# Two transformer layers: latent attention, then differential attention, each with feed-forward

A Trainium2 kernel in Tile, and a series of changes to it. Each change is traced through the code, then its result is given.

The kernel runs two layers over 1024 tokens of width 1024: a latent attention with rotary parts, a feed-forward block, a differential attention and a second feed-forward block, with layer norms between. fp32 operands are split into a high and a low `F32R` tile and multiplied in three TensorE passes into PSUM tiles of tags `s`, `m`, `t` and `o`. `attention` walks 64 blocks of (head, 128 query rows): it scores `la` blocks ahead, turns the probabilities, mixes them with the values once per pair of blocks, and runs projection work from `fill` slots. In the first attention the probabilities are scaled by `PSCALE` into F16 high and low halves, transposed by DMA from `nc.sync`, and copied by ScalarE and GpSimd into `pt` tiles. Tile orders all engines by the reads and writes in the order in which the code makes them, with rotating slots per tag and a few `behind` edges.

## The inputs

The reference program's inputs, by name, type and shape:

~~~text
x: float32 [1, 1024, 1024]
mla_w_in: float32 [1, 1024, 704]
mla_g_q: float32 [1, 384]
mla_g_kv: float32 [1, 256]
mla_w_uq: float32 [1, 384, 1536]
mla_w_ukv: float32 [1, 256, 2048]
mla_w_o: float32 [1, 1024, 1024]
diff_w_in: float32 [1, 1024, 3072]
diff_lam_q1: float32 [1, 64]
diff_lam_k1: float32 [1, 64]
diff_lam_q2: float32 [1, 64]
diff_lam_k2: float32 [1, 64]
diff_g_sub: float32 [1, 128]
diff_w_o: float32 [1, 1024, 1024]
ln_mix_g: float32 [2, 1024]
ln_mix_b: float32 [2, 1024]
ffn_w_gu: float32 [2, 1024, 5632]
ffn_w_down: float32 [2, 2816, 1024]
ln_ffn_g: float32 [2, 1024]
ln_ffn_b: float32 [2, 1024]
~~~

## The kernel

This version passes the check below. Parts that the changes do not touch are left out, as marked.

~~~python
import itertools
import math
from contextlib import ExitStack
import concourse.bass as bass
import concourse.tile as tile
from concourse import mybir
from concourse._compat import with_exitstack
F32 = mybir.dt.float32
F32R = mybir.dt.float32r
F16 = mybir.dt.float16
AF = mybir.ActivationFunctionType
ALU = mybir.AluOpType
PSUM = bass.MemoryType.PSUM
DRAM = bass.MemoryType.DRAM
P = 128
S = 1024
D = 1024
NTB = S // P
KD = D // P
H = 8
RQ = 384
RKV = 256
NQ = RQ // P
NKV = RKV // P
ROPE = 64
DFF = 2816
NFF = DFF // P
ALPHA = 4.0 ** 0.25
LN_EPS = 1e-5
RMS_EPS = 1e-6
MLA_SCALE = float(192.0 ** -0.5)
LAMBDA_INIT = 0.8 - 0.6 * math.exp(-0.3)
BIGF = 3.0e38
PS_BUFS = (4, 2, 2)
PS_BUFS_A = (2, 3, 3)
PS_BUFS_A1 = (3, 3, 0, 2)
PSCALE = float(2 ** 15)
PS_BUFS_B = (3, 2, 2, 1)
LAG = 5
LINE = (
# ... lines 41 to 43 left out
LAST_ORDER = (6, 7, 4, 5, 2, 3, 0, 1)
# ... lines 45 to 77 left out
):
    nc = tc.nc
    V, A, G, T = nc.vector, nc.scalar, nc.gpsimd, nc.tensor
    cp = ctx.enter_context(tc.tile_pool(name="cp", bufs=1, side="right"))
    cst = cp.tile([P, 48], F32, tag="cst", name="cst")
    ones = cp.tile([P, P], F32R, tag="ones", name="ones")
    ident = cp.tile([P, P], F32, tag="ident", name="ident")
    cp.tile([P, 200], F32, tag="edge", name="edge")
    sp = ctx.enter_context(tc.tile_pool(name="sp", bufs=8))
    base = ctx.enter_context(tc.tile_pool(name="base", bufs=1))
    base.tile([P, 48], F32, tag="pad", name="pad")
    wp = ctx.enter_context(tc.tile_pool(name="wp", bufs=3))
    big = ctx.enter_context(tc.tile_pool(name="big", bufs=6))
    ps, ps_bufs, ps_stack = None, None, None
    def banks(name, bufs):
        nonlocal ps, ps_bufs, ps_stack
        if ps_stack is not None:
            ps_stack.close()
        ps_stack, ps_bufs = ExitStack(), bufs
        ps = ps_stack.enter_context(tc.tile_pool(name=name, bufs=1, space=PSUM, reuse_waits="tile"))
    banks("ps0", PS_BUFS_A)
    dr = ctx.enter_context(tc.tile_pool(name="dr", bufs=1, space=DRAM))
    mhalf = cst[:, 0:2]
    V.memset(mhalf, -0.5)
    mean = wp.tile([P, P], F32, tag="wr", name="mean", bufs=2)
    V.memset(mean, 1.0 / P)
    idle = ps.tile([P, 512], F32, tag="s", bufs=PS_BUFS_A[0], name="idle")
# ... lines 105 to 108 left out
    def f32(t):
        return t.bitcast(F32)
    def big_tile(name, dt=F32R):
        return big.tile([P, 2, 1024], dt, tag="big", name=name)
    def ps_s(name):
        return ps.tile([P, 512], F32, tag="s", bufs=ps_bufs[0], name=name)
    def ps_m(name):
        return ps.tile([P, 512], F32, tag="m", bufs=ps_bufs[1], name=name)
    def ps_t(name):
        return ps.tile([P, 512], F32, tag="t", bufs=ps_bufs[2], name=name)
    def ps_o(name):
        return ps.tile([P, 512], F32, tag="o", bufs=ps_bufs[3], name=name) if len(ps_bufs) > 3 else ps_m(name)
    def small(name, n=1, tag="small", bufs=22):
        return sp.tile([P, 2], F32, tag=tag, name=name, bufs=bufs)[:, :n]
    def load_w(src, cols, name, hi=None, lo=None, eng=None, raw=None, ins=False):
        if raw is None:
            raw = wp.tile([P, 1024], F32, tag="wr", bufs=2, name=f"r_{name}")
        ends["load"] = nc.sync.dma_start(raw[:, :cols], src).ins
        if hi is None:
            hi = wp.tile([P, 1024], F32R, tag="wh", name=f"h_{name}")
            lo = wp.tile([P, 1024], F32R, tag="wl", name=f"l_{name}")
# ... lines 130 to 133 left out
    def mm3(ps_out, pairs):
        n = len(pairs)
        for i, (lh, ll, rh, rl) in enumerate(pairs):
            T.matmul(ps_out, lh, rh, start=(i == 0), stop=False)
            T.matmul(ps_out, lh, rl, start=False, stop=False)
            T.matmul(ps_out, ll, rh, start=False, stop=(i == n - 1))
    def tr(ps_out, in_):
        return T.transpose(ps_out, in_, ident).ins
    def bcast_row(pool, src, n, name, tag, queue=None):
        t = pool.tile([P, n], F32, tag=tag, name=name, bufs=1)
        ends.setdefault("rows", []).append((queue or nc.gpsimd).dma_start(t, src.partition_broadcast(P)).ins)
        return t
    def behind(i, j):
        tc.add_manual_dep(
            i, j.name,
            mybir.DependencyInfo(mybir.DependencyClass.NoSync, mybir.DependencyReason.DATA),
            reason="kept in program order",
        )
    def layer_norm(z, sums, junk, y, g, b, name, dst, n=1):
        nmu, ssq, ve, rs = (
            small(f"{t}_{name}", 2, t if n > 1 else "small", 4 if n > 1 else 22) for t in ("nmu", "ssq", "ve", "rs")
# ... lines 155 to 168 left out
        for i in range(n):
            c = slice(i * D // n, (i + 1) * D // n)
            order.append(V.scalar_tensor_tensor(y[:, c], y[:, c], rs, b[:, c], ALU.mult, ALU.add).ins)
            nc.sync.dma_start(dst[:, c], y[:, c])
        ends["ln"] = order
        return squares[0].ins, centred.ins, scaled.ins
    def to_xT(y, xT, tb, name, where):
        hf, c = tb // 4, (tb % 4) * P
        for kq in range(0, KD, 4):
            pt = where[kq // 4](f"xTp_{name}_{kq}")
            for k in range(4):
                tr(pt[:, k * P:(k + 1) * P], y[:, (kq + k) * P:(kq + k + 1) * P])
            pv = pt.rearrange("p (k t) -> p k t", k=4)
            hi = xT[0][hf][:, kq:kq + 4, c:c + P]
            lo = xT[1][hf][:, kq:kq + 4, c:c + P]
            A.copy(hi, pv)
            V.tensor_tensor(lo, pv, f32(hi), ALU.subtract)
    def new_xT(pool, name):
        t = {
            (p, hf): pool.tile([P, KD, 512], F32R, tag=f"xT{p}{hf}", name=f"xT{p}{hf}_{name}")
            for hf in range(2) for p in range(2)
        }
        return [[t[p, hf] for hf in range(2)] for p in range(2)]
    ends = {}
    def softmax_block(lp, q_pass, s_bias, i, scale, name, sm=None):
# ... lines 194 to 196 left out
        l = lp.tile([P, 1024], F32, tag="l", name=f"l_{name}")
        mx = BIGF
        for b in range(nb):
            s = ps_s(f"s_{name}_{b}")
            ks = slice(b * w, (b + 1) * w)
            for j, (lh, rh) in enumerate(q_pass):
                T.matmul(s[:, :w], lh, rh[:, ks], start=(j == 0), stop=(j == len(q_pass) - 1))
            bv = s_bias[:, 896 - P * i + b * w:896 - P * i + (b + 1) * w]
            m = small(f"mx_{name}_{b}")
            V.tensor_tensor_reduce(l[:, ks], s[:, :w], bv, -scale, mx, ALU.add, ALU.min, m)
            mx = m
        whole = sm is None
        if whole:
            sm = small(f"sm_{name}")
        ends["exp"] = A.activation(l[:, :n], l[:, :n], AF.Exp, bias=mx, scale=-1.0, accum_out=sm).ins
        if not whole:
            return l
        r = small(f"r_{name}")
        V.reciprocal(r, sm)
        return l, r
    def transpose_block(ptp, pts, l, i, name):
        qc = (i % 2) * P
        for jq in range(i // 4 + 1):
            nj = min(4, i + 1 - 4 * jq)
            pt = ps_t(f"pt_{name}_{jq}")
            for jj in range(nj):
                j = 4 * jq + jj
                tr(pt[:, jj * P:(jj + 1) * P], l[:, j * P:(j + 1) * P])
            for jp in range(2 * jq, 2 * jq + (nj + 1) // 2):
                n = min(2, i + 1 - 2 * jp)
                if i % 2 == 0:
                    pts[jp] = tuple(
                        ptp.tile([P, 2, 256], F32R, tag=f"pt{c}", name=f"pt{c}_{name}_{jp}") for c in "hl"
                    )
                src = pt[:, (jp % 2) * 256:(jp % 2) * 256 + n * P].rearrange("p (j q) -> p j q", j=n)
                hv, lv = (t[:, :n, qc:qc + P] for t in pts[jp])
                ends["pth"] = A.copy(hv, src).ins
                ends["ptl"] = V.tensor_tensor(lv, src, f32(hv), ALU.subtract).ins
    def turn_by_dma(dst, src, i):
        n = 2 * (i + 1)
        t = dst.rearrange("p (n q) -> p n q", q=P)[:, :n]
        nc.sync.dma_start_transpose(t, src[:, :n * P])
        return t.rearrange("p (a j) q -> p a j q", a=2)
    def operands(ptp, pts, t, i, name):
        qc = (i % 2) * P
        for jp in range(i // 2 + 1):
            n = min(2, i + 1 - 2 * jp)
            if i % 2 == 0:
                x = ptp.tile([P, 2, 2, 256], F32R, tag="pt", name=f"pt_{name}_{jp}")
                pts[jp] = (x[:, 0], x[:, 1], x)
            dst, src = pts[jp][2][:, :, :n, qc:qc + P], t[:, :, 2 * jp:2 * jp + n]
            if jp in (1, 2):
                G.tensor_copy(dst, src)
            else:
                ends["pth"] = A.copy(dst, src).ins
    def pv_group(pts, g, v_of, name):
        po = ps_o(f"o_{name}")
        nj = 2 * g + 2
        for j in range(nj):
            hi, lo = pts[j // 2][:2]
            vh, vl = v_of(j)
            c = slice(P, 256) if j == nj - 1 else slice(0, 256)
            first, last = j == 0, j == nj - 1
            for a, b, st, sp_ in ((vh, hi, first, False), (vh, lo, False, False), (vl, hi, False, last)):
                T.matmul(po[:, c], a, b[:, j % 2, c], start=st, stop=sp_, skip_group_check=True)
        return po
    def attention(score, turn, mix, fill, la, hp, send=None):
        blocks = [(h, i) for h in range(H - 1) for i in range(NTB)] + [(H - 1, i) for i in LAST_ORDER]
        for fn in fill.get(-1, ()):
            fn()
        for b in range(la):
            score(*blocks[b])
        if send:
            send(*blocks[0])
        for b, (h, i) in enumerate(blocks):
            if send and b + 1 < len(blocks):
                send(*blocks[b + 1])
            if b and i % 2 == 0:
                mix(blocks[b - 1][0], blocks[b - 1][1] // 2)
            if b + la < len(blocks):
                with tc.high_priority(hp[0]):
                    score(*blocks[b + la])
            with tc.high_priority(hp[1]):
                turn(h, i)
            for fn in fill.get(b, ()):
                fn()
        mix(blocks[-1][0], blocks[-1][1] // 2)
    def out_proj(side, w_o, o_dram, x_src, x_dst, lng, lnb, xo):
        with tc.tile_pool(name="op0", bufs=2, side=side, reuse_waits="tile") as pool:
# ... lines 286 to 288 left out
            for h in range(H):
                dst = ()
                if h in (0, 1, 2, 3, 7):
                    t = big_tile(f"wo0_{h}")
                    dst = (t[:, 0], t[:, 1])
                elif h == 6:
                    t = pool.tile([P, 2, D], F32R, tag=f"wo{h}", name=f"wo0_{h}", bufs=1)
                    dst = (t[:, 0], t[:, 1])
                if h < H - 2:
                    wo.append(load_w(w_o[h], 1024, f"wo0_{h}", *dst))
                    continue
                raw = wp.tile([P, 1024], F32, tag="wr", bufs=2, name=f"r_wo0_{h}")
                nc.sync.dma_start(raw, w_o[h])
                wo.append(dst)
                if h == H - 2:
                    behind(A.copy(dst[0], raw).ins, ends["exp"])
                    behind(G.tensor_tensor(dst[1], raw, f32(dst[0]), ALU.subtract).ins, ends["norm"])
            prev = None
            for tb in LAST_ORDER:
                nm = f"a0_{tb}"
                of = pool.tile([P, H, P], F32, tag="of", name=f"of_{nm}", bufs=2)
                src = o_dram[tb // 2][:, :, (tb % 2) * P:(tb % 2) * P + P]
                nc.sync.dma_start(of, src.rearrange("h p q -> p h q"))
                ot = pool.tile([P, 2, D], F32R, tag="oh", name=f"oh_{nm}").rearrange("p a (h q) -> p a h q", h=H)
                oh, ol = ot[:, 0], ot[:, 1]
                first = tb == LAST_ORDER[0]
                for hs in (slice(0, 4), slice(4, 8)) if first else (slice(0, 8),):
                    i = A.copy(oh[:, hs], of[:, hs]).ins
                    j = V.tensor_tensor(ol[:, hs], of[:, hs], f32(oh[:, hs]), ALU.subtract).ins
                    if first:
                        behind(i, ends["pth"])
                        behind(j, ends["ptl"])
                if first:
                    behind(A.copy(wo[-1][0], raw).ins, i)
                    behind(V.tensor_tensor(wo[-1][1], raw, f32(wo[-1][0]), ALU.subtract).ins, j)
                zy = pool.tile([P, 2, D], F32, tag="zy", name=f"zy_{nm}")
                z, y = zy[:, 0], zy[:, 1]
                nc.sync.dma_start(z, x_src[tb * P:(tb + 1) * P, :])
                sums = small(f"sum_{nm}", 2)
                junk = []
                for nh in range(2):
# ... lines 330 to 333 left out
                    V.scalar_tensor_tensor(
                        z[:, c], z[:, c], ALPHA, m, ALU.mult, ALU.add, accum_out=sums[:, nh:nh + 1]
                    )
                if tb == LAST_ORDER[-1]:
# ... lines 338 to 343 left out
    class OutProj:
        HEADS = H - 2
        def __init__(self, side, w_dr, o_dram, o_here, x_src, x_dst, scale):
            self.st = ExitStack()
            self.pool = self.st.enter_context(tc.tile_pool(name="op1", bufs=2, side=side, reuse_waits="tile"))
# ... lines 349 to 353 left out
            for h in range(H):
                if h < self.HEADS:
                    t = self.pool.tile([P, 2, D], F32, tag=f"wo{h}", name=f"wo1_{h}", bufs=1)
# ... lines 357 to 359 left out
                else:
                    t = [wp.tile([P, D], F32, tag=f"w{p}", name=f"w{p}o1_{h}") for p in "hl"]
# ... lines 362 to 364 left out
        def turned(self, tb, after=None):
# ... lines 366 to 368 left out
            of = (wp if k < 4 else self.pool).tile(
# ... lines 370 to 373 left out
            if tb == LAST_ORDER[0]:
                hl = [wp.tile([P, D], F32R, tag=f"w{p}", name=f"o{p}_{nm}") for p in "hl"]
            else:
                if first:
                    t = self.pool.tile([P, 2, D], F32R, tag="oh", name=f"oh_{nm}", bufs=1)
# ... lines 379 to 383 left out
        def of(self, tb):
# ... lines 385 to 389 left out
            if first:
                self.z[tb] = self.pool.tile([P, D], F32, tag=f"z{tb}", name=f"z_{nm}", bufs=1)
# ... lines 392 to 397 left out
        def split(self, tb, hs, o, after=None):
            oh, ol = (t[:, hs] for t in self.oh[tb])
            i = A.activation(oh, o, AF.Copy, scale=self.scale).ins
            if after is not None:
                behind(i, after)
            V.scalar_tensor_tensor(ol, o, self.scale, f32(oh), ALU.mult, ALU.subtract)
        def product(self, tb, nh, heads, stop):
# ... lines 405 to 410 left out
            for h in heads:
                for a, w in ((oh, 0), (oh, 1), (ol, 0)):
# ... lines 413 to 415 left out
                    )
        def added(self, tb, nh, scale, last):
            z, c = self.z[tb], slice(nh * 512, nh * 512 + 512)
            kw = {"accum_out": self.sums[tb][:, nh:nh + 1]} if last else {}
            V.scalar_tensor_tensor(z[:, c], z[:, c], scale, self.m[tb, nh], ALU.mult, ALU.add, **kw)
        def early(self, tb, heads):
            for nh in range(2):
                self.product(tb, nh, heads, heads[-1] == self.HEADS - 1)
            if heads[-1] == self.HEADS - 1:
                for nh in range(2):
                    self.added(tb, nh, ALPHA, False)
                    del self.m[tb, nh]
        def late(self, tb):
            self.split(tb, slice(self.HEADS, H), self.o_here(tb))
            first = tb in LAST_ORDER[:2]
            for nh in range(2):
                self.product(tb, nh, range(self.HEADS if first else 0, H), True)
                self.added(tb, nh, 1.0 if first else ALPHA, True)
# ... lines 434 to 474 left out
    def new_x(pools, name):
        xo = {}
        for kh in range(2):
            xo[kh, 0] = [
                pools[0].tile([P, 4, 512], F32R, tag=f"x{p}{kh}", name=f"x{p}{kh}_{name}", bufs=1) for p in "hl"
            ]
        for tag, pool, keys in (("ra", pools[1], ((1, 0), (1, 1))), ("rb", pools[2], ((0, 0), (0, 1)))):
            for kh, th in keys:
                xo["r", kh, th] = pool.tile([P, 4, 512], F32, tag=tag, name=f"xr{kh}{th}_{name}", bufs=2)
        return xo
    def split(dst, src, eng):
        hi, lo = dst
        A.copy(hi, src)
        return eng.tensor_tensor(lo, src, f32(hi), ALU.subtract).ins
    turns = {"op": 0}
    def op_unit(src, eng, name, tags=("wh", "wl"), pool=None):
        tag = tags[turns["op"] % len(tags)]
        turns["op"] += 1
        where = wp if tag in ("wh", "wl") else pool
        t = where.tile([P, 2, 512], F32R, tag=tag, name=f"op_{name}", bufs=6 if pool is where else 3)
        turns["hi"] = A.copy(t[:, 0], src).ins
        turns["last"] = eng.tensor_tensor(t[:, 1], src, f32(t[:, 0]), ALU.subtract).ins
        return t
    def swap(side):
        return "left" if side == "right" else "right"
    def ffn(side, xo, xst, pending, layer, x_src, x_dst, lng, lnb, next_x, spare=()):
        nm = f"f{layer}"
        groups = ((0, 4), (4, 8), (8, 10), (10, 11))
        h_dr = [dr.tile([7, P, b - a, 512], F32, name=f"h_dr{layer}_{a}") for a, b in groups]
        xst[2].close()
        st = ExitStack()
        pool = st.enter_context(tc.tile_pool(name=f"ff{layer}", bufs=1, side=side, reuse_waits="tile"))
        pool4 = st.enter_context(tc.tile_pool(name=f"ft{layer}", bufs=1, side=swap(side), reuse_waits="tile"))
# ... lines 508 to 511 left out
        pg_dr = dr.tile([npre // 2, P, 4, 512], F32, name=f"pg_dr{layer}")
        def p1g0(n):
            t, i = (tmp[n], 2) if n in tmp and n > 1 else (pg[n // 2], 2 * (n % 2))
            return t[:, i], t[:, i + 1]
# ... lines 516 to 526 left out
        def load(n):
            if n in r or n >= NFF:
                return
            r[n] = big_tile(f"gr{layer}_{n}", F32).rearrange("p a (b c) -> p (a b) c", b=2)
            nc.sync.dma_start(r[n], w_gu[layer, order[n]])
        def load_pre(n, eng):
            if n % 2 == 0:
                pg[n // 2] = big_tile(f"pg{layer}_{n}", F32).rearrange("p a (b c) -> p (a b) c", b=2)
            t = wp.tile([P, 2, 512], F32, tag="wr", name=f"gp{layer}_{n}", bufs=2)
            nc.sync.dma_start(t, w_gu[layer, order[n], :, :2])
            for i, pr in enumerate("12"):
                ops[n, pr] = op_unit(t[:, i], eng, f"gp{layer}_{n}_{pr}")
                if layer and n == 3:
                    behind(turns["hi"], ends["p1"])
        begun, summed, allowed = set(), [], []
        def formed(*args):
            i = V.tensor_tensor(*args).ins
            if allowed:
                behind(i, allowed[-1])
        def prepare(n, pr):
# ... lines 547 to 560 left out
            if pr == "7":
                s3 = wp.tile([P, 2, 512], F32, tag="wr", name=f"s3_{layer}_{n}", bufs=2)[:, 0]
# ... lines 563 to 569 left out
        def added_up(*args):
            summed.append(V.tensor_tensor(*args).ins)
# ... lines 572 to 616 left out
        def new_tmp(n):
            if n == NFF - 1:
                tmp[n] = big_tile(f"tmp{layer}_{n}", F32).rearrange("p a (b c) -> p (a b) c", b=2)
                return
            tmp[n] = pool_a.tile([P, 4, 512], F32, tag="ra", name=f"tmp{layer}_{n}", bufs=2)
            if 1 < n < npre:
                nc.sync.dma_start(tmp[n][:, 2:4], pg_dr[n // 2][:, 2 * (n % 2):2 * (n % 2) + 2])
# ... lines 624 to 641 left out
        def gates(n):
            for pr in "12":
                for i in (n, n + 1):
                    consume(i, pr)
            if n:
                nc.sync.dma_start(pg_dr[n // 2], pg[n // 2])
# ... lines 648 to 659 left out
        for key, where in (("t2", pool), ("t1", pool), ("b22", pool), ("t3", pool), ("t4", pool4)):
            xs[key] = [
                where.tile([P, 4, 512], F32R, tag=f"{key}{p}", name=f"{key}{p}_{nm}") for p in "hl"
            ]
        def part(key, k, src, eng):
            split([t[:, k] for t in xs[key]], src[:, k], eng)
# ... lines 666 to 703 left out
        pool = st.enter_context(tc.tile_pool(name=f"fd{layer}", bufs=1, side=side, reuse_waits="tile"))
        stx = ExitStack()
        poolh = stx.enter_context(tc.tile_pool(name=f"fh{layer}", bufs=2, side=swap(side), reuse_waits="tile"))
        poolx = stx.enter_context(tc.tile_pool(name=f"fx{layer}", bufs=1, side=swap(side), reuse_waits="tile"))
# ... lines 708 to 711 left out
        tt = {
            j: poolx.tile([P, 2, 512], F32, tag=f"tt{j}", name=f"tt{layer}_{j}")
            for j in (range(11) if swap(side) == "left" else reversed(range(11)))
        }
        chain, in_order, banks_read, w_low = [], [], [], []
        def load_down(dst, src):
            i = nc.sync.dma_start(dst, src).ins
            if in_order or len(chain) == 5:
                behind(i, chain[-1])
            chain.append(i)
        def from_h(s, name, tags=tags, late=False):
            for gi, (j0, j1) in enumerate(thirds):
                r = poolh.tile([P, 4, 512], F32, tag="rawh", name=f"rh{layer}_{name}_{gi}")
# ... lines 725 to 734 left out
        def w_block(kh, cs, name):
            for gi, (j0, j1) in enumerate(thirds):
                r = big_tile(f"rw{layer}_{name}_{gi}", F32).rearrange("p a (b c) -> p (a b) c", b=2)
                src = w_dn[layer, 11 * kh + j0:11 * kh + j1, :, cs].rearrange("f p c -> p f c")
                load_down(r[:, :j1 - j0], src)
                for j in range(j0, j1):
                    yield r[:, j - j0]
        def unit(src, name, eng=G, tags=tags):
            return op_unit(src, eng, f"w{layer}_{name}", tags, pool)
        def b11():
            for j in range(11):
                load_down(tt[j][:, 0], w_dn[layer, j, :, 0:512])
                yield unit(tt[j][:, 0], f"b11_{j}", V if j < early else G)
        def t1():
            for j in range(11):
                load_down(tt[j][:, 1], w_dn[layer, j, :, 512:1024])
                V.tensor_tensor(tt[j][:, 0], tt[j][:, 1], tt[j][:, 0], ALU.subtract)
                yield unit(tt[j][:, 0], f"t1_{j}")
        def t2():
            for j, r in enumerate(w_block(1, hi_half, "t2")):
                for i in range(2):
                    behind(V.tensor_tensor(tt[j][:, i], r, tt[j][:, i], ALU.subtract).ins, turns["h"])
                yield unit(tt[j][:, 0], f"t2_{j}")
        def t3():
            for j in range(11):
                yield unit(tt[j][:, 1], f"t3_{j}")
        def block(kh, cs, name):
            for j, r in enumerate(w_block(kh, cs, name)):
                yield unit(r, f"{name}_{j}")
        def t4():
            def subtracted():
                for j, r in enumerate(w_block(1, lo_half, "t4")):
                    i = V.tensor_tensor(r, r, tt[j][:, 0], ALU.subtract).ins
                    if j > 1:
                        behind(i, banks_read[-1] if j == 2 or next_x is not None else turns["last"])
                    yield r, i
# ... lines 771 to 775 left out
            for j in range(11):
                r = ready[j][0]
                t = poolx.tile([P, 2, 512], F32R, tag=f"tt{j}", name=f"wt4{layer}_{j}")
# ... lines 779 to 785 left out
        def step(o, h, w, tb, first, last):
            c = slice(tb * P, (tb + 1) * P)
            return [
                T.matmul(
                    o, h[:, a, c], w[:, b_], start=(first and (a, b_) == (0, 0)), stop=(last and a == 1),
                    skip_group_check=True,
                ).ins for a, b_ in ((0, 0), (0, 1), (1, 0))
            ]
        def whole(o, hs, ws, first):
            for j, (h, w) in enumerate(zip(hs, ws)):
                for tb in range(4):
                    step(o[tb], h, w, tb, first and j == 0, j == 10)
        def rows(half, tb):
            return tb + 4 - 4 * half
        def added(half, cs, o, tb, acc=None, scale=1.0):
            n = rows(half, tb)
            banks_read.append(V.scalar_tensor_tensor(
                z[n][:, cs], z[n][:, cs], scale, o, ALU.mult, ALU.add,
                **({} if acc is None else {"accum_out": sums[n][:, acc:acc + 1]}),
            ).ins)
        def finish(tb, junk, y=None):
            y = z[tb] if y is None else y
            return layer_norm(z[tb], sums[tb], junk, y, g, b, f"{nm}_{tb}", x_dst[tb * P:(tb + 1) * P, :],
                              2 if next_x is None and tb < 4 else 1)
        def accumulators(name, tag):
            if tag == "x":
                return [ps_s(f"d{name}{layer}_{t}") for t in range(4)]
            return [(ps_m if t < 2 else ps_t)(f"d{name}{layer}_{t}") for t in range(4)]
# ... lines 814 to 830 left out
        for tb in range(4):
            z[tb] = pool.tile([P, D], F32, tag="zd", name=f"z{layer}_{tb}", bufs=4)
        for tb in range(4, 8):
            z[tb] = pool.tile([P, D], F32, tag="zu", name=f"z{layer}_{tb}", bufs=4)
# ... lines 835 to 866 left out
        def last(t, y):
            added(1, lo_half, y4[t], t, 0)
            finish(t, [y4[t], y4[t]], y)
            ended[t] = [banks_read[-1]] + ends["ln"]
# ... lines 871 to 890 left out
        else:
# ... lines 892 to 901 left out
            junk = wp.tile([P, 2, 512], F32, tag="wr", name=f"junk_{nm}", bufs=2)
# ... lines 903 to 917 left out
    o_dr = [[dr.tile([H, P, 256], F32, name=f"o_dr{l}_{g}") for g in range(4)] for l in range(2)]
    wo_dr = [dr.tile([P, 2, D], F32, name=f"wo_dr{h}") for h in range(H)]
    xs_dr = [dr.tile([S, D], F32, name=f"xs_dr{l}") for l in range(3)]
    lat4 = [[big_tile(f"c{p}{hf}").rearrange("p a (b t) -> p (a b) t", b=2) for hf in range(2)] for p in range(2)]
    ast = ExitStack()
    krp = ast.enter_context(tc.tile_pool(name="krp", bufs=1))
    lat2 = [big_tile("ck_hi"), krp.tile([P, 2, S], F32R, tag="cklo", name="ck_lo")]
    kr1, kr2 = lat2[0][:, 1], lat2[1][:, 1]
    def lat(p, k, t0, n):
        if k < 4:
            return lat4[p][t0 // 512][:, k, t0 % 512:t0 % 512 + n]
        return lat2[p][:, 0, t0:t0 + n]
    early = ast.enter_context(tc.tile_pool(name="a1e", bufs=1))
    ba, cos, sin = (early.tile([P, S], F32, tag=n, name=n) for n in ("ba", "cos", "sin"))
    with tc.tile_pool(name="a0", bufs=2, side="right") as pool:
        xs, win = {}, []
        def load_x(tb, k0=0, k1=KD, queue=None):
            if tb not in xs:
                xs[tb] = [
                    pool.tile([P, D], dt, tag=tag, name=f"{tag}_{tb}", bufs=2 if tag == "x" else 3)
# ... lines 938 to 944 left out
        def load_w_in(k, n=1):
            hi = pool.tile([P, 704], F32R, tag=f"wih{k}", name=f"wih{k}", bufs=1)
            lo = pool.tile([P, 704], F32R, tag=f"wil{k}", name=f"wil{k}", bufs=1)
            raw = pool.tile([P, 704], F32, tag="wraw", name=f"wraw{k}", bufs=5)
# ... lines 949 to 968 left out
        kt = pool.tile([P, NTB, P], F32, tag="kt", name="kt", bufs=1)
# ... lines 970 to 973 left out
        def project(tbs):
            ms = [(ps_m(f"hq{tb}"), ps_t(f"hk{tb}")) for tb in tbs]
            for k in range(KD):
                kc = slice(k * P, (k + 1) * P)
                wh, wl = win[k]
                for tb, (hq, hk) in zip(tbs, ms):
                    _, xh, xl = xs[tb]
                    for lh, w, st, sp_ in (
                        (xh, wh, k == 0, False), (xh, wl, False, False), (xl, wh, False, k == KD - 1)
                    ):
                        T.matmul(hq[:, :384], lh[:, kc], w[:, 0:384], start=st, stop=sp_)
                        T.matmul(hk[:, :320], lh[:, kc], w[:, 384:704], start=st, stop=sp_)
            return ms
        def latents(tb, hq, hk):
            junk = pool.tile([P, 384], F32, tag="junk", name=f"junk{tb}")
            ssq = small(f"ssq{tb}", 2)
            A.activation(junk, hq[:, :384], AF.Square, accum_out=ssq[:, 0:1])
            A.activation(junk[:, :256], hk[:, :256], AF.Square, accum_out=ssq[:, 1:2])
            ve = small(f"cve{tb}", 2)
            V.tensor_scalar(ve[:, 0:1], ssq[:, 0:1], 1.0 / RQ, RMS_EPS, ALU.mult, ALU.add)
            V.tensor_scalar(ve[:, 1:2], ssq[:, 1:2], 1.0 / RKV, RMS_EPS, ALU.mult, ALU.add)
            rs = small(f"crs{tb}", 2)
            G.tensor_tensor(rs, ve, mhalf, ALU.pow)
            cn = pool.tile([P, 768], F32, tag="cn", name=f"cn{tb}")
            ra = pool.tile([P, 64], F32, tag="ra", name=f"ra{tb}")
            rb = pool.tile([P, 64], F32, tag="rb", name=f"rb{tb}")
            V.tensor_tensor(ra, hk[:, 256:320], kt[:, tb, 0:64], ALU.mult)
            V.tensor_tensor(rb[:, 0:32], hk[:, 288:320], kt[:, tb, 64:96], ALU.mult)
            V.tensor_tensor(rb[:, 32:64], hk[:, 256:288], kt[:, tb, 96:128], ALU.mult)
            V.tensor_tensor(cn[:, 640:704], ra, rb, ALU.add)
            V.tensor_tensor(cn[:, 704:768], ra, rb, ALU.add)
            V.scalar_tensor_tensor(cn[:, :384], hq[:, :384], rs[:, 0:1], gq, ALU.mult, ALU.mult)
            V.scalar_tensor_tensor(cn[:, 384:640], hk[:, :256], rs[:, 1:2], gk, ALU.mult, ALU.mult)
            return cn
        def turn_c(tb, cn):
            hf, c, tcs = tb // 4, slice((tb % 4) * P, (tb % 4) * P + P), slice(tb * P, tb * P + P)
            for k0, nk, dst in ((0, 4, [t[hf][:, :, c] for t in lat4]), (4, 2, [t[:, :, tcs] for t in lat2])):
                pc = ps_s(f"cp{tb}_{k0}")
                for k in range(nk):
                    tr(pc[:, k * P:(k + 1) * P], cn[:, (k0 + k) * P:(k0 + k + 1) * P])
                src = pc[:, :nk * P].rearrange("p (k t) -> p k t", k=nk)
                A.copy(dst[0], src)
                V.tensor_tensor(dst[1], src, f32(dst[0]), ALU.subtract)
        done = []
        for tbs in ((0, 1), (2,), (3,), (4,), (5,), (6,), (7,)):
# ... lines 1019 to 1028 left out
    def constants():
        nc.gpsimd.dma_start(gs, g_sub)
        V.tensor_scalar(gs, gs, 1.0 - LAMBDA_INIT, None, ALU.mult)
        t = wp.tile([P, 5, 64], F32, tag="wr", name="lv", bufs=2)
        for i, src in enumerate((lam_q1, lam_k1, lam_q2, lam_k2)):
            nc.gpsimd.dma_start(t[:, i], src.partition_broadcast(P))
        dots = t[:, 4, :2]
        for i in range(2):
            V.tensor_tensor(t[:, 2 * i], t[:, 2 * i], t[:, 2 * i + 1], ALU.mult)
            V.tensor_reduce(dots[:, i:i + 1], t[:, 2 * i], mybir.AxisListType.X, ALU.add)
        A.activation(dots, dots, AF.Exp)
        V.tensor_tensor(nlam, dots[:, 1:2], dots[:, 0:1], ALU.subtract)
        V.tensor_scalar(nlam, nlam, -LAMBDA_INIT, None, ALU.add)
    banks("ps1", PS_BUFS_A1)
    with ast as st:
        pool = st.enter_context(tc.tile_pool(name="a1", bufs=2, reuse_waits="tile"))
        vp = st.enter_context(tc.tile_pool(name="a1v", bufs=12, side="right", reuse_waits="tile"))
        lp = st.enter_context(tc.tile_pool(name="a1l", bufs=3, side="right", reuse_waits="tile"))
        ptp = st.enter_context(tc.tile_pool(name="a1p", bufs=4, side="right", reuse_waits="tile"))
        hp = st.enter_context(tc.tile_pool(name="a1h", bufs=1, side="right", reuse_waits="tile"))
        for t, src in ((cos, c_cos), (sin, c_sin), (ba, c_bias_a)):
            behind(nc.sync.dma_start(t, src).ins, ends["win"])
        vt, qr, qn, kn, wts, lt, pts = {}, {}, {}, {}, {}, {}, {}
        def q_rope(pr, hf):
            if hf == 0:
# ... lines 1054 to 1062 left out
            ra = early.tile([P, 512], F32, tag="qra", name=f"qra{pr}_{hf}")
            rb = early.tile([P, 512], F32, tag="qrb", name=f"qrb{pr}_{hf}")
            V.tensor_tensor(ra, m, cos[:, hs], ALU.mult)
            for a, b in ((0, 32), (32, 0), (64, 96), (96, 64)):
                V.tensor_tensor(rb[a:a + 32, :], m[b:b + 32, :], sin[b:b + 32, hs], ALU.mult)
            G.tensor_tensor(ra, ra, rb, ALU.add)
            q0 = pool.tile([P, 512], F32R, tag="qr0", name=f"qr0_{pr}_{hf}", bufs=3)
            q1 = pool.tile([P, 512], F32R, tag="qr1", name=f"qr1_{pr}_{hf}", bufs=3)
            A.copy(q0[0:64, :], ra[0:64, :])
            V.tensor_tensor(q0[64:128, :], ra[0:64, :], f32(q0[0:64, :]), ALU.subtract)
            A.copy(q1[64:128, :], ra[64:128, :])
            V.tensor_tensor(q1[0:64, :], ra[64:128, :], f32(q1[64:128, :]), ALU.subtract)
            qr[2 * pr, hf] = q0
            qr[2 * pr + 1, hf] = q1
        def values(pr, tb):
# ... lines 1078 to 1084 left out
            vh = vp.tile([P, 256], F32R, tag="vh", name=f"vh{pr}_{tb}")
            vl = vp.tile([P, 256], F32R, tag="vl", name=f"vl{pr}_{tb}")
            A.copy(vh, m[:, :256])
            V.tensor_tensor(vl, m[:, :256], f32(vh), ALU.subtract)
            vt[pr, tb] = (vh, vl)
        def q_nope(h, hf):
# ... lines 1091 to 1099 left out
            qh = pool.tile([P, 512], F32R, tag="qh", name=f"qh{h}_{hf}", bufs=3)
            ql = pool.tile([P, 512], F32R, tag="ql", name=f"ql{h}_{hf}", bufs=3)
            A.copy(qh, m)
            V.tensor_tensor(ql, m, f32(qh), ALU.subtract)
            qn[h, hf] = (qh, ql)
        def k_nope(h, hf):
            wh, wl = wts["h", h]
            if hf == 0:
                kn[h] = tuple(pool.tile([P, S], F32R, tag=f"kn{p}", name=f"kn{p}_{h}") for p in range(2))
# ... lines 1109 to 1112 left out
            mm3(m, [(wh[:, (3 + k) * P:(4 + k) * P], wl[:, (3 + k) * P:(4 + k) * P],
                     lat(0, NQ + k, t0, 512), lat(1, NQ + k, t0, 512)) for k in range(NKV)])
            A.copy(kh[:, hs], m)
            V.tensor_tensor(kl[:, hs], m, f32(kh[:, hs]), ALU.subtract)
        def score_a(h, i):
            hf, c = i // 4, slice((i % 4) * P, (i % 4) * P + P)
            (qh, ql), (kh, kl), qq = qn[h, hf], kn[h], qr[h, hf]
            l, r = softmax_block(
                lp,
                [(qh[:, c], kh), (qh[:, c], kl), (ql[:, c], kh), (qq[:, c], kr1), (qq[:, c], kr2)],
                ba, i, MLA_SCALE, f"a{h}_{i}",
            )
            n = (i + 1) * P
            r2 = small(f"r2a{h}_{i}")
            V.tensor_scalar(r2, r, PSCALE, None, ALU.mult)
            t = hp.tile([P, 2 * S], F16, tag="h16", name=f"h16_{h}_{i}", bufs=2)
            ends["norm"] = G.tensor_scalar(t[:, :n], l[:, :n], r2, 1.0, ALU.mult, ALU.mult).ins
            ends["ptl"] = V.scalar_tensor_tensor(
                t[:, n:2 * n], l[:, :n], r2, t[:, :n], ALU.mult, ALU.subtract).ins
            lt[h, i] = t
        def send_a(h, i):
            t = hp.tile([P, 2 * S], F16, tag="t16", name=f"t16_{h}_{i}", bufs=3)
            lt[h, i] = turn_by_dma(t, lt[h, i], i)
        def turn_a(h, i):
            operands(ptp, pts.setdefault((h, i // 2), {}), lt.pop((h, i)), i, f"a{h}_{i}")
        def mix_a(h, g):
            hc = slice((h % 2) * P, (h % 2) * P + P)
            po = pv_group(pts.pop((h, g)), g, lambda j: tuple(v[:, hc] for v in vt[h // 2, j]), f"a{h}_{g}")
            ob = vp.tile([P, 256], F32, tag="ob", name=f"ob{h}_{g}", bufs=2)
            A.activation(ob, po[:, :256], AF.Copy, scale=1.0 / PSCALE)
            nc.scalar.dma_start(o_dr[0][g][h], ob)
        fill = {}
        def at(slot, fn, *args):
            fill.setdefault(slot, []).append(lambda: fn(*args))
        for fn, args in ((q_rope, (0, 0)), (q_nope, (0, 0)), (k_nope, (0, 0))):
            at(-1, fn, *args)
        for slot, tbs in ((0, (0, 1)), (2, (2, 3)), (3, (4, 5)), (4, (6, 7))):
            for tb in tbs:
                at(slot, values, 0, tb)
        at(0, q_rope, 0, 1)
        at(0, q_nope, 0, 1)
        at(0, k_nope, 0, 1)
        for h in range(1, H):
            b = 8 * (h - 1)
            if h % 2 == 0:
# ... lines 1158 to 1160 left out
                at(b + 7, q_rope, h // 2, 1)
            at(b + 1, q_nope, h, 0)
            at(b + 2, k_nope, h, 0)
            at(b + (6 if h < H - 1 else 3), q_nope, h, 1)
            at(b + (7 if h < H - 1 else 4), k_nope, h, 1)
        at(12, constants)
        attention(score_a, turn_a, mix_a, fill, 3, (0, 0), send_a)
    banks("ps2", PS_BUFS)
    def x_pools(name, side):
        stacks = [ExitStack() for _ in range(3)]
        pools = [
            x.enter_context(tc.tile_pool(name=f"{n}{name}", bufs=1, side=side, reuse_waits="tile"))
            for x, n in zip(stacks, ("xo", "xa", "xb"))
        ]
        return new_x(pools, name), stacks + [pools[1]]
    xst, wts = ExitStack(), {}
    def next_x():
        pool = xst.enter_context(tc.tile_pool(name="xp0", bufs=1, side="right", reuse_waits="tile"))
        wts["v", 0] = [load_w(w_b_v[0, kh], 1024, f"wbv0_{kh}") for kh in range(2)]
        return new_xT(pool, "f0")
    xo, stacks = x_pools("m0", "right")
    pending = out_proj("left", w_o_a, o_dr[0], x, xs_dr[0], ln_mix_g[0], ln_mix_b[0], xo)
    def split_wo(h, c):
        cs = slice(c * 512, c * 512 + 512)
        raw = wp.tile([P, 1024], F32, tag="wr", name=f"pwo{h}_{c}", bufs=2)[:, :512]
        nc.sync.dma_start(raw, w_o_b[h][:, cs])
        nc.sync.dma_start(wo_dr[h][:, :, cs], f32(op_unit(raw, V, f"pwo{h}_{c}")))
    xT, rest, normed = ffn(
        "left", xo, stacks, pending, 0, xs_dr[0], xs_dr[1], ln_ffn_g[0], ln_ffn_b[0], next_x,
        [lambda h=h, c=c: split_wo(h, c) for h in range(H) for c in range(2)],
    )
    banks("ps3", PS_BUFS_B)
    with ExitStack() as st:
        lp = st.enter_context(tc.tile_pool(name="b1l", bufs=5, reuse_waits="tile"))
        pool = st.enter_context(tc.tile_pool(name="b1", bufs=2, reuse_waits="tile"))
        ptp = st.enter_context(tc.tile_pool(name="b1p", bufs=4, reuse_waits="tile"))
        bb = pool.tile([P, S], F32, tag="bb", name="bb", bufs=1)
        nc.sync.dma_start(bb, c_bias_b)
        vt, lt, pts, sqs, q_slot = {}, {}, {}, {}, {}
        qt = [big_tile(f"bq{j}") for j in range(2)]
        kt = [big_tile(f"bk{j}") for j in range(2)]
        ob = big_tile("bo", F32)
        q_hi = [qt[0][:, 0], qt[0][:, 1], qt[1][:, 0]]
        q_lo = [qt[1][:, 1]] + [pool.tile([P, S], F32R, tag=f"ql{j}", name=f"ql{j}", bufs=1) for j in range(2)]
# ... lines 1205 to 1210 left out
        def values_b(pr, tb):
# ... lines 1212 to 1222 left out
            vh = pool.tile([P, 256], F32R, tag="vh", name=f"bvh{pr}_{tb}", bufs=10)
            vl = pool.tile([P, 256], F32R, tag="vl", name=f"bvl{pr}_{tb}", bufs=10)
            i = A.copy(vh, m[:, :256])
            j = V.tensor_tensor(vl, m[:, :256], f32(vh), ALU.subtract)
            vt[pr, tb] = (vh, vl)
# ... lines 1228 to 1278 left out
        def turn_b(h, i):
            transpose_block(ptp, pts.setdefault((h, i // 2), {}), lt.pop((h, i)), i, f"b{h}_{i}")
        def mix_b(h, g):
            hc = slice((h % 2) * P, (h % 2) * P + P)
            po = pv_group(pts.pop((h, g)), g, lambda j: tuple(v[:, hc] for v in vt[h // 2, j]), f"b{h}_{g}")
            V.tensor_copy(o_rows(h, g), po[:, :256])
        def o_rows(h, g, n=1):
            return ob[:, h % 2, g * 256:(g + n) * 256]
        def last_rows(tb):
            return ob[:, :, tb * P:(tb + 1) * P]
        def norm_b(h, g0=0, g1=4):
            t = lp.tile([P, S], F32, tag="l", name=f"sq{h}_{g0}")
# ... lines 1291 to 1316 left out
        def at(slot, fn, *args):
            fill.setdefault(slot, []).append(lambda: fn(*args))
        def table():
            tc.keep_in_program_order(A.add_instruction(mybir.InstLoadActFuncSet(
                name=nc.get_next_instruction_name(), act_func_set_id=6, engine=mybir.EngineType.Activation)))
        def first_values():
            for tb in range(4, 8):
                out_of_banks = values_b(0, tb)
                if tb < 7:
                    for i, j in zip(normed[tb - 3], out_of_banks):
                        behind(i, j)
# ... lines 1328 to 1354 left out
        def begin_out():
            xst.close()
            proj.append(OutProj("right", wo_dr, o_dr[1], last_rows, xs_dr[1], xs_dr[2], gs))
# ... lines 1358 to 1373 left out
def kernel(**inputs):
# ... lines 1375 to 1379 left out
    def cc(v):
        return np.ascontiguousarray(v)
# ... lines 1382 to 1443 left out
    for name, v in arrays.items():
        v = cc(v)
        dram[f"in_{name}"] = v
        args.append(nc.dram_tensor(f"in_{name}", v.shape, mybir.dt.from_np(v.dtype), kind="ExternalInput").ap())
    args.append(nc.dram_tensor("out_0_dram", (S, D), F32, kind="ExternalOutput").ap())
# ... lines 1449 to 1453 left out
~~~

## The check

Each version is built for the chip and then run in the instruction-level simulator with its race detector on. The run must end, and the outputs must be finite and agree with the reference within bounds. A version can fail by a data race (a PSUM bank conflict among them), a semaphore race, a deadlock, NaN or inf, wrong values, a read of memory that it has not written, or a refusal by the build. The simulator fills memory that was never written with NaN and refuses most reads of bytes that still belong to an earlier tile. Tile gives a tile its slot at its first write; tiles of one tag take their slots in the order in which the code first writes them, while other ready work may be reordered; a deadlock over slots is found when the kernel is built.

## Change 1, to the kernel above

~~~diff
--- before.py
+++ after.py
@@ -1151,7 +1151,7 @@
                 at(slot, values, 0, tb)
         at(0, q_rope, 0, 1)
         at(0, q_nope, 0, 1)
-        at(0, k_nope, 0, 1)
+        at(1, k_nope, 0, 1)
         for h in range(1, H):
             b = 8 * (h - 1)
             if h % 2 == 0:
~~~

The change moves the trace of `k_nope(0, 1)` from fill slot 0 to fill slot 1 of the first attention. Two things are to be checked: whether the second halves of `kn[0]` are written before `score_a(0, 4)` reads them with a lookahead of 3, and whether the weights in `wts["h", 0]` still hold their slots when `k_nope(0, 1)` reads them.

`attention` scores blocks 0 to 2 before its loop. In iteration `b` it traces `score(*blocks[b + la])`, with `la` equal to 3, and only afterwards the functions in `fill.get(b, ())`. Block 4 is `(0, 4)`, so its score stands in iteration 1, ahead of fill slot 1. There `n = (i + 1) * P` is 640, and the scores need `kh` and `kl` over 640 columns. `k_nope(0, 0)` in slot -1 has written 512 of them; the others come from `A.copy(kh[:, hs], m)` and the subtraction into `kl` in `k_nope(0, 1)`, which is now traced after the read.

Tile makes a read wait only for writes already traced, so these matmuls wait for no write of the columns from 512 on. `kn[0]` is the first tile of its tags, so columns 512 to 639 still belong to whatever lay there before pool `a1`.

For the weights, `at` appends `k_nope(0, 1)` to slot 1 before the loop appends `q_nope(1, 0)`, and a slot of `wts["h", 0]` is released only after all its readers. That place holds; the score's read of `kn[0]` does not.

Verdict: it reads memory that it has not written, or goes out of bounds.

Result: the version read memory that it had not written, or went out of bounds.

~~~text
RuntimeError: Attempt to read data for sbuf tensor kn0_0_962 (id: 138) accessed memory that's potentially conflicting with
  - xh_7_791 (line 937, id: 117)
~~~

## Change 2, to the kernel above

~~~diff
--- before.py
+++ after.py
@@ -1139,8 +1139,8 @@
             hc = slice((h % 2) * P, (h % 2) * P + P)
             po = pv_group(pts.pop((h, g)), g, lambda j: tuple(v[:, hc] for v in vt[h // 2, j]), f"a{h}_{g}")
             ob = vp.tile([P, 256], F32, tag="ob", name=f"ob{h}_{g}", bufs=2)
-            A.activation(ob, po[:, :256], AF.Copy, scale=1.0 / PSCALE)
-            nc.scalar.dma_start(o_dr[0][g][h], ob)
+            A.copy(ob, po[:, :256])
+            nc.sync.dma_start(o_dr[0][g][h], ob)
         fill = {}
         def at(slot, fn, *args):
             fill.setdefault(slot, []).append(lambda: fn(*args))
~~~

The change has `mix_a` copy `po` into `ob` with a plain `A.copy` and store it through `nc.sync` in place of `nc.scalar`. Two things are to be checked: whether `o_dr[0]` receives values at the scale that `out_proj` expects, given `PSCALE` in `r2`, and whether the stores of `ob` can share the `nc.sync` queue with `dma_start_transpose` without a cycle of waits.

`score_a` sets `r2` to `r` times `PSCALE`, which is 2 to the 15th, and both F16 halves of `h16` are formed with `r2`. `turn_by_dma` and `operands` only move them, so `po` holds 32768 times the attention output. The removed `A.activation` applied `scale=1.0 / PSCALE`; `A.copy` applies no factor, so `o_dr[0]` receives the 32768-fold values. `out_proj` loads them into `of`, splits them with `A.copy` and a subtraction, and adds the product by `z[:, c], z[:, c], ALPHA, m, ALU.mult, ALU.add`. No step there divides. The term beside `ALPHA` times `x` is 32768 times too large, and the layer norm rescales a sum from which the residual has all but vanished. The numbers stay finite in fp32 and are wrong.

On `nc.sync`, a store waits for `po`, whose operands come from transposes of blocks traced earlier. The transpose of block `b + 1` waits for its `h16` and for one of three `t16` slots, both settled by earlier code, so no circle closes. The Trainium skill's DMA page says that a transpose beside ordinary DMAs needs no guard. What fails is the scale.

Verdict: it gives wrong values.

Result: the version gave wrong values.

~~~text
output 0 (1, 1024, 1024): relative error 4.434e-01 (under 2e-2 is asked for); farthest at (0, 864, 451): -1.6301045417785645 for 0.6267274618148804
~~~

## Change 3, to the kernel above

~~~diff
--- before.py
+++ after.py
@@ -1161,8 +1161,8 @@
                 at(b + 7, q_rope, h // 2, 1)
             at(b + 1, q_nope, h, 0)
             at(b + 2, k_nope, h, 0)
-            at(b + (6 if h < H - 1 else 3), q_nope, h, 1)
-            at(b + (7 if h < H - 1 else 4), k_nope, h, 1)
+            at(b + (6 if h < H - 1 else 4), q_nope, h, 1)
+            at(b + (7 if h < H - 1 else 5), k_nope, h, 1)
         at(12, constants)
         attention(score_a, turn_a, mix_a, fill, 3, (0, 0), send_a)
     banks("ps2", PS_BUFS)
~~~

The change moves the last head's `q_nope(h, 1)` and `k_nope(h, 1)` one fill slot later each. Two things are to be checked: whether the `qh` and `ql` slots are released in time for the moved `q_nope(7, 1)`, and whether the second halves of `kn[7]` are written before `score_a(7, 6)`, the first block of `LAST_ORDER`, reads them.

Tags `qh` and `ql` have three slots. For the last two heads the calls are `q_nope(6, 0)` in fill slot 41, `q_nope(6, 1)` in 46, `q_nope(7, 0)` in 49 and the moved `q_nope(7, 1)` in 52. The fourth needs the slot of the first, whose last reader is `score_a(6, 3)`, block 51, traced in iteration 48. That place holds.

For head 7, `b` is 48, so `k_nope(7, 1)` now sits in slot 53. Block 56 is `(7, 6)`, and with `la` 3 its score is traced in iteration 53, where `score(*blocks[b + la])` stands before the `fill.get(b, ())` loop. `score_a(7, 6)` covers `n = (i + 1) * P`, 896 keys, while `k_nope(7, 0)` has written 512 columns.

Columns 512 to 895 of `kn[7]` are thus read with no write traced before, and Tile has no write of them for the matmul to wait on. Tags `kn0` and `kn1` have two slots; head 6 is still live in slot 50, so head 7 takes head 5's, and those bytes still carry head 5's keys. On a chip, too, the scores would use the wrong keys.

Verdict: it reads memory that it has not written, or goes out of bounds.

Result: the version read memory that it had not written, or went out of bounds.

~~~text
RuntimeError: Attempt to read data for sbuf tensor kn0_7_3818 (id: 791) accessed memory that's potentially conflicting with
  - kn0_5_2972 (line 1108, id: 598)
~~~

## Change 4, to the kernel above

~~~diff
--- before.py
+++ after.py
@@ -1124,7 +1124,7 @@
             )
             n = (i + 1) * P
             r2 = small(f"r2a{h}_{i}")
-            V.tensor_scalar(r2, r, PSCALE, None, ALU.mult)
+            G.tensor_scalar(r2, r, PSCALE, 1.0, ALU.mult, ALU.mult)
             t = hp.tile([P, 2 * S], F16, tag="h16", name=f"h16_{h}_{i}", bufs=2)
             ends["norm"] = G.tensor_scalar(t[:, :n], l[:, :n], r2, 1.0, ALU.mult, ALU.mult).ins
             ends["ptl"] = V.scalar_tensor_tensor(
~~~

The change computes `r2` in `score_a` with a two-operation `G.tensor_scalar` in place of `V.tensor_scalar`. Two things are to be checked: whether `r2` holds `r` times `PSCALE` before `G.tensor_scalar` and `V.scalar_tensor_tensor` read it, and whether the added GpSimd instruction fits the queue's order with `q_rope` and `operands` without a cycle over the `small` and `h16` slots.

`V.reciprocal` writes `r`, a `[P, 1]` slice in the SBUF pool `sp`. The new instruction multiplies it by `PSCALE`, 2 to the 15th, and by 1.0, so `r2` is the same product as before. The next GpSimd instruction, kept in `ends["norm"]`, takes `r2` as its per-partition scalar. The Trainium skill's GPSIMD page states that consecutive Pool instructions are no barrier between cores, but that each core serves its own 16 partitions; here a partition's `r2` is written and read by one core, and Tile sees the write before both reads. `V.scalar_tensor_tensor` also reads `t[:, :n]`, which that GpSimd instruction writes, so it stood behind GpSimd already.

`r2` takes one of 22 `small` slots at the same point, and `h16` keeps two. The new instruction waits for `r` and for its slot, which `ends["norm"]` already waited for through `r2`. Later `small` tiles follow its write, which waits on none of them. The GpSimd work of `q_rope` and `operands` waits only for instructions traced before it. No circle forms.

Verdict: it passes the check.

Result: the version passed the check.

## Change 5, to the kernel above

~~~diff
--- before.py
+++ after.py
@@ -7,7 +7,6 @@
 from concourse._compat import with_exitstack
 F32 = mybir.dt.float32
 F32R = mybir.dt.float32r
-F16 = mybir.dt.float16
 AF = mybir.ActivationFunctionType
 ALU = mybir.AluOpType
 PSUM = bass.MemoryType.PSUM
@@ -33,8 +32,6 @@
 BIGF = 3.0e38
 PS_BUFS = (4, 2, 2)
 PS_BUFS_A = (2, 3, 3)
-PS_BUFS_A1 = (3, 3, 0, 2)
-PSCALE = float(2 ** 15)
 PS_BUFS_B = (3, 2, 2, 1)
 LAG = 5
 LINE = (
@@ -260,17 +257,13 @@
             for a, b, st, sp_ in ((vh, hi, first, False), (vh, lo, False, False), (vl, hi, False, last)):
                 T.matmul(po[:, c], a, b[:, j % 2, c], start=st, stop=sp_, skip_group_check=True)
         return po
-    def attention(score, turn, mix, fill, la, hp, send=None):
+    def attention(score, turn, mix, fill, la, hp):
         blocks = [(h, i) for h in range(H - 1) for i in range(NTB)] + [(H - 1, i) for i in LAST_ORDER]
         for fn in fill.get(-1, ()):
             fn()
         for b in range(la):
             score(*blocks[b])
-        if send:
-            send(*blocks[0])
         for b, (h, i) in enumerate(blocks):
-            if send and b + 1 < len(blocks):
-                send(*blocks[b + 1])
             if b and i % 2 == 0:
                 mix(blocks[b - 1][0], blocks[b - 1][1] // 2)
             if b + la < len(blocks):
@@ -1039,13 +1032,11 @@
         A.activation(dots, dots, AF.Exp)
         V.tensor_tensor(nlam, dots[:, 1:2], dots[:, 0:1], ALU.subtract)
         V.tensor_scalar(nlam, nlam, -LAMBDA_INIT, None, ALU.add)
-    banks("ps1", PS_BUFS_A1)
     with ast as st:
         pool = st.enter_context(tc.tile_pool(name="a1", bufs=2, reuse_waits="tile"))
         vp = st.enter_context(tc.tile_pool(name="a1v", bufs=12, side="right", reuse_waits="tile"))
-        lp = st.enter_context(tc.tile_pool(name="a1l", bufs=3, side="right", reuse_waits="tile"))
-        ptp = st.enter_context(tc.tile_pool(name="a1p", bufs=4, side="right", reuse_waits="tile"))
-        hp = st.enter_context(tc.tile_pool(name="a1h", bufs=1, side="right", reuse_waits="tile"))
+        lp = st.enter_context(tc.tile_pool(name="a1l", bufs=4, side="right", reuse_waits="tile"))
+        ptp = st.enter_context(tc.tile_pool(name="a1p", bufs=5, side="right", reuse_waits="tile"))
         for t, src in ((cos, c_cos), (sin, c_sin), (ba, c_bias_a)):
             behind(nc.sync.dma_start(t, src).ins, ends["win"])
         vt, qr, qn, kn, wts, lt, pts = {}, {}, {}, {}, {}, {}, {}
@@ -1123,24 +1114,16 @@
                 ba, i, MLA_SCALE, f"a{h}_{i}",
             )
             n = (i + 1) * P
-            r2 = small(f"r2a{h}_{i}")
-            V.tensor_scalar(r2, r, PSCALE, None, ALU.mult)
-            t = hp.tile([P, 2 * S], F16, tag="h16", name=f"h16_{h}_{i}", bufs=2)
-            ends["norm"] = G.tensor_scalar(t[:, :n], l[:, :n], r2, 1.0, ALU.mult, ALU.mult).ins
-            ends["ptl"] = V.scalar_tensor_tensor(
-                t[:, n:2 * n], l[:, :n], r2, t[:, :n], ALU.mult, ALU.subtract).ins
-            lt[h, i] = t
-        def send_a(h, i):
-            t = hp.tile([P, 2 * S], F16, tag="t16", name=f"t16_{h}_{i}", bufs=3)
-            lt[h, i] = turn_by_dma(t, lt[h, i], i)
+            ends["norm"] = G.tensor_scalar(l[:, :n], l[:, :n], r, 1.0, ALU.mult, ALU.mult).ins
+            lt[h, i] = l
         def turn_a(h, i):
-            operands(ptp, pts.setdefault((h, i // 2), {}), lt.pop((h, i)), i, f"a{h}_{i}")
+            transpose_block(ptp, pts.setdefault((h, i // 2), {}), lt.pop((h, i)), i, f"a{h}_{i}")
         def mix_a(h, g):
             hc = slice((h % 2) * P, (h % 2) * P + P)
             po = pv_group(pts.pop((h, g)), g, lambda j: tuple(v[:, hc] for v in vt[h // 2, j]), f"a{h}_{g}")
             ob = vp.tile([P, 256], F32, tag="ob", name=f"ob{h}_{g}", bufs=2)
-            A.activation(ob, po[:, :256], AF.Copy, scale=1.0 / PSCALE)
-            nc.scalar.dma_start(o_dr[0][g][h], ob)
+            A.copy(ob, po[:, :256])
+            nc.sync.dma_start(o_dr[0][g][h], ob)
         fill = {}
         def at(slot, fn, *args):
             fill.setdefault(slot, []).append(lambda: fn(*args))
@@ -1151,7 +1134,7 @@
                 at(slot, values, 0, tb)
         at(0, q_rope, 0, 1)
         at(0, q_nope, 0, 1)
-        at(0, k_nope, 0, 1)
+        at(1, k_nope, 0, 1)
         for h in range(1, H):
             b = 8 * (h - 1)
             if h % 2 == 0:
@@ -1161,10 +1144,10 @@
                 at(b + 7, q_rope, h // 2, 1)
             at(b + 1, q_nope, h, 0)
             at(b + 2, k_nope, h, 0)
-            at(b + (6 if h < H - 1 else 3), q_nope, h, 1)
-            at(b + (7 if h < H - 1 else 4), k_nope, h, 1)
+            at(b + (6 if h < H - 1 else 4), q_nope, h, 1)
+            at(b + (7 if h < H - 1 else 5), k_nope, h, 1)
         at(12, constants)
-        attention(score_a, turn_a, mix_a, fill, 3, (0, 0), send_a)
+        attention(score_a, turn_a, mix_a, fill, 2, (0, 0))
     banks("ps2", PS_BUFS)
     def x_pools(name, side):
         stacks = [ExitStack() for _ in range(3)]
~~~

The change replaces the first attention's scaled F16 DMA transposes with `transpose_block`, keeps the `ps0` banks, resizes `lp` and `ptp`, and sets the lookahead to 2. Two things are to be checked: whether `ps_t`, `ps_o` and the `l` and `pt` tags have enough slots for the traced order, and whether the moved `k_nope` calls write `kn` before `score_a` reads it.

`banks("ps0", PS_BUFS_A)` stays open, giving `s`, `m` and `t` 2, 3 and 3 banks, eight in all. `len(ps_bufs)` is 3, so `ps_o` returns a `ps_m` tile. Each `pt` of `ps_t` is emptied by `A.copy(hv, src)` and the subtraction in `transpose_block`, and `po` by `A.copy(ob, po[:, :256])`, so neither outlives its step. Iteration `b` scores block `b + 2` before turning block `b`: three `l` tiles are live for four slots. An even block makes `i // 2 + 1` tiles of `pth` and of `ptl`, four at most, after the previous pair's `mix`; five slots cover them. The removed `h16` and `t16` freed more SBUF than these pools gain.

`k_nope(0, 1)` runs in slot 1, and block `(0, 4)` is scored in iteration 2. `k_nope(7, 1)` runs in slot 53, and block 56, `(7, 6)`, is scored in iteration 54. Both writes are traced before the reads, so Tile makes the matmuls wait.

The scale leaves at both ends: `l` is multiplied by `r`, and `po` is copied plainly. `transpose_block` still sets `ends["pth"]` and `ends["ptl"]` for `out_proj`.

Verdict: it passes the check.

Result: the version passed the check.
